# A change to a kernel

A Trainium2 kernel in raw Bass. Each change is traced through the code before it is run; then its result is given, and at the end why.

## The inputs

From the reference program:

~~~python
D_MODEL = 2048
BATCH = 1
SEQ = 256
DEPTH = 1
CHUNK = 64
D_MIX = D_MODEL
D_LRU = D_MIX // 2
D_POOL = D_MIX - D_LRU
LRU_HEADS = 16
LRU_HEAD_DIM = D_LRU // LRU_HEADS
CONV_WIDTH = 4
LRU_C = 8.0
POOL_WINDOWS = (2, 4, 8, 16)
POOL_GROUPS = len(POOL_WINDOWS)
POOL_GROUP_DIM = D_POOL // POOL_GROUPS
D_FF = ((8 * D_MODEL + 3 * 256 - 1) // (3 * 256)) * 256
N_MOD = 6
EPS = 1e-6
N_HEADS_MLA = 8
Q_LORA_RANK = 512
KV_LORA_RANK = 512
QK_NOPE_DIM = 128
QK_ROPE_DIM = 64
QK_HEAD_DIM = QK_NOPE_DIM + QK_ROPE_DIM
V_HEAD_DIM = 128
MLA_WIDTH = N_HEADS_MLA * V_HEAD_DIM
N_HEADS_SB = 8
SB_HEAD_DIM = 128
SB_WIDTH = N_HEADS_SB * SB_HEAD_DIM
D_FF_2 = -(-8 * D_MODEL // (3 * 256)) * 256
D_IN = Q_LORA_RANK + KV_LORA_RANK + QK_ROPE_DIM + 3 * SB_WIDTH + 2 * D_MODEL
Q_BLOCK = 128
ROPE_THETA = 10000.0
_drawn_inputs = setup_inputs
def setup_inputs(seed=0):
    out = dict(first_inputs(seed))
    for name, value in second_inputs(seed + 1).items():
        if name != "x":
            out[name + "_2"] = value
    return out
def setup_inputs(seed=0):
    import zlib
    import numpy as np
    out = dict(_drawn_inputs(seed))
    spreads = {}
    factors = {'g_norm_mix': 3.612,
     'b_conv': 4.468,
     'b_rg_a': 8.0,
     'b_rg_i': 8.0,
     'ls_pool': 2.705,
     'g_norm_ffn': 3.661,
     'g_norm1_2': 7.178,
     'g_norm2_2': 4.204,
     'g_q_latent_2': 8.0,
     'g_kv_latent_2': 8.0,
     'g_q_head_2': 8.0,
     'g_k_head_2': 8.0}
    for name, (base, spread) in spreads.items():
        noise = np.random.default_rng([zlib.crc32(name.encode()), seed]).standard_normal(out[name].shape)
        drawn = base * np.exp(spread * noise) if base else spread * noise
        out[name] = __import__('jax').numpy.asarray(drawn.astype(out[name].dtype))
    for name, factor in factors.items():
        out[name] = (out[name] * factor).astype(out[name].dtype)
    return out
~~~

## The kernel

This version passes the check below. Parts that the changes do not touch are left out, as marked.

~~~python
import numpy as np
from contextlib import ExitStack
import concourse.bass as bass
from concourse import mybir
F32 = mybir.dt.float32
F32R = mybir.dt.float32r
I32 = mybir.dt.int32
ALU = mybir.AluOpType
ACT = mybir.ActivationFunctionType
AX_X = mybir.AxisListType.X
T = 256
D = 2048
P = 128
KT = D // P
D_FF = 5632
# ... lines 16 to 18 left out
COLS = 512
ADA_COLS = 1024
NF = D_FF // COLS
# ... lines 22 to 35 left out
ND = NF - 1
# ... lines 37 to 45 left out
def native_before(s):
    return sum(max(0, min(s, last) - first) for first, last in NATIVE)
# ... lines 48 to 66 left out
POOL_LO = (2 * U_FFN2 + 64, 2 * U_FFN2 + 64 + 24 * (NF - 5))
def on_pool(s):
    return POOL_LO[0] <= s < POOL_LO[1] and (s - POOL_LO[0]) % 3 == 2
# ... lines 70 to 80 left out
class Count:
    def __init__(self):
        self.at, self.start, self.per, self.turn = 0, 0, 0, None
    def enter(self, turn, per):
        self.start, self.per, self.turn = self.at, per, turn
    def leave(self, turns):
        assert self.at - self.start == self.per, (self.at - self.start, self.per)
        self.at, self.per = self.start + self.per * turns, 0
    def value(self, more=0, times=1, over=1):
        n = (self.at + more) // over * times
        if not self.per:
            return n
        assert self.per % over == 0
        return self.turn * (self.per // over * times) + n
class Counts:
    def __init__(self):
        self.unit, self.sub = Count(), Count()
        self.A, self.B, self.C = Count(), Count(), Count()
        self.ada, self.ada_group = Count(), Count()
        self.gate, self.hid = Count(), Count()
        self.quad, self.chain = Count(), Count()
        self.lows, self.pool_lows = Count(), Count()
        self.all = dict(unit=self.unit, sub=self.sub, A=self.A, B=self.B, C=self.C, ada=self.ada,
                        ada_group=self.ada_group, gate=self.gate, hid=self.hid, quad=self.quad, chain=self.chain,
                        lows=self.lows, pool_lows=self.pool_lows)
    def enter(self, turn, **per):
        for name, count in self.all.items():
            count.enter(turn, per.get(name, 0))
    def leave(self, turns):
        for count in self.all.values():
            count.leave(turns)
# ... lines 112 to 118 left out
def build(nc, x, c_rows, positions, rows_src, weights, ada_w, base_const, att_const, rg_a, rg_i, w_pool, out):
    w_in, w_out, w_gate, w_up, w_down, w_in2, w_uq, w_ukv, w_pa, w_pb, w_out2, w_ffin2, w_ffout2 = weights
    with ExitStack() as ctx:
# ... lines 122 to 146 left out
        YF = place("YF", [P, KT, T])
        RAW = [place(f"RAW{i}", [P, 4, COLS]) for i in range(4)]
        WHI = [place(f"WHI{i}", [P, 2, COLS], F32R) for i in range(2)]
        WLO = [place(f"WLO{i}", [P, 2, COLS], F32R) for i in range(2)]
        WHI.append(WHI2)
        WLO.append(WLO2)
# ... lines 153 to 189 left out
        BAND = [yf[:, WIDE * n:WIDE * (n + 1)] for n in range(5)]
        LEFT, RIGHT = ([yf[:, 5 * WIDE + 272 * n + at:5 * WIDE + 272 * n + at + w] for n in range(4)]
                       for at, w in ((0, 144), (144, 128)))
        POOLED = [YF[:, 12:16, :], R[:, 16:20, :]]
        FT = [tiles(48 + 2 * n, 2).rearrange("p (a b) -> p a b", a=4) for n in range(4)]
        GT_ROW, GF_ROW = tiles(24, 8), tiles(32, 8)
        TMP = tiles(40, 4).rearrange("p (a b) -> p a b", a=2)
        JUNK = [tiles(44, 2), tiles(46, 2)]
        GAINED = [tiles(56 + 4 * n, 4).rearrange("p (a b) -> p a b", a=2) for n in range(2)]
        SS, RS, MS = SM[:, 32:48], SM[:, 48:52], SM[:, 52:56]
        RS1, TOTAL = SM[:, 48:50], SM[:, 56:58]
        SUM8 = SM[:, 16:24]
        TINY = SM[:, 63:64]
        SUMS = SS.rearrange("p (g t n) -> p g t n", g=2, t=2)
        chunk = lambda t, n: t[:, :, n * 512:(n + 1) * 512]
        row = lambda t, n: t[:, n * 512:(n + 1) * 512].rearrange("p (a b) -> p a b", a=1).to_broadcast([P, 2, 512])
        KR = lambda hp, a: 28 + 2 * (hp % 2) + a
        gf_at = COL["g_norm_final"]
        gf_row = next(src for block_at, r, n, c0, c1, src in rows_src if (block_at * P + r, n) == (gf_at, KT))\
            .rearrange("(o r) n -> o (r n)", o=1)
# ... lines 210 to 216 stand in the diff
        ada_op, ada_red, ada_bias = sem("ada_op"), sem("ada_red"), sem("ada_bias")
        yf_quad, h_hi, h_quad = sem("yf_quad"), sem("h_hi"), sem("h_quad")
        xhat, x_turned, xt_in, mc_done = sem("xhat"), sem("x_turned"), sem("xt_in"), sem("mc_done")
        ft_in, h_tb, x_half = sem("ft_in"), sem("h_tb"), sem("x_half")
        ft_two, h_two = sem("ft_two"), sem("h_two")
        act_chain, dve_chain, pool_chain = sem("act_chain"), sem("dve_chain"), sem("pool_chain")
        mix_w, base_in, c_in, con_in, pos_in, rows_in, x_rows = (
            sem(n) for n in ("mix_w", "base_in", "c_in", "con_in", "pos_in", "rows_in", "x_rows"))
        c_t, prm_t, prm_ready, praw_zero, cact = (
            sem(n) for n in ("c_t", "prm_t", "prm_ready", "praw_zero", "cact"))
        sq_ready, ms_ready, rt_ready = (sem(n) for n in ("sq_ready", "ms_ready", "rt_ready"))
        x_step, x_gained, gf_in = sem("x_step"), sem("x_gained"), sem("gf_in")
        row_mm, row_ev, row_out, gt_row = sem("row_mm"), sem("row_ev"), sem("row_out"), sem("gt_row")
        gate_done, up_done, hid_t, hid_hi, hid_lo = (
            sem(n) for n in ("gate_done", "up_done", "hid_t", "hid_hi", "hid_lo"))
        conv_step, lam_done, c8_done, rg_mm, rg_sig, a_done, tanh_done, gelu_done, m2_done, root_done = (
            sem(n) for n in ("conv_step", "lam_done", "c8_done", "rg_mm", "rg_sig", "a_done", "tanh_done",
                             "gelu_done", "m2_done", "root_done"))
        conv_first, ix_done = sem("conv_first"), sem("ix_done")
        bands, pooled_mm, pooled, pool_mm, pool_ev = (
            sem(n) for n in ("bands", "pooled_mm", "pooled", "pool_mm", "pool_ev"))
        lat_sq, lat_ss, lat_ms, lat_rt, lat_ev, ang_done, trig_done = (
            sem(n) for n in ("lat_sq", "lat_ss", "lat_ms", "lat_rt", "lat_ev", "ang_done", "trig_done"))
        lat_folded, hd_folded = sem("lat_folded"), sem("hd_folded")
        z_mm, z_dve, z_act, sp_done, u_mm, w_dve, a_act, y_mm, y_ev = (
            sem(n) for n in ("z_mm", "z_dve", "z_act", "sp_done", "u_mm", "w_dve", "a_act", "y_mm", "y_ev"))
        hd_sq, hd_ss, hd_ms, hd_rt, rope_in, rope_swap, hd_scaled = (
            sem(n) for n in ("hd_sq", "hd_ss", "hd_ms", "hd_rt", "rope_in", "rope_swap", "hd_scaled"))
        s_mm, s_dve, p_act, p_dve, pt_mm, pt_ev, o_mm, o_ev = (
            sem(n) for n in ("s_mm", "s_dve", "p_act", "p_dve", "pt_mm", "pt_ev", "o_mm", "o_ev"))
        s_out = sem("s_out")
        tiny_set = sem("tiny_set")
        m_turned = sem("m_turned")
        ctx.enter_context(nc.allow_non_contiguous_dma("column blocks of the weights"))
        block = ctx.enter_context(nc.Block())
        @block.sync
        def _(sp):
            c = Counts()
            def slot_free():
                last = 2 * (c.unit.at - 4)
                if any(first <= last < end for first, end in NATIVE):
                    sp.wait_ge(pe_sub, last + 2)
                elif last >= 0:
# ... lines 260 to 266 stand in the diff
                slot = slot_free()
                sp.dma_start(RAW[slot][:, :, :], w[:, bass.ds(k, 4), bass.ds(col, COLS)]).then_inc(raw_in[slot], 16)
            def group(w, col, kq=4):
                for q in range(kq):
                    load(w, 4 * q, col)
            def row_to_dram(k):
                sp.wait_ge(row_ev, k + 1)
                sp.dma_start(row_dram[k:k + 1, :].rearrange("o (r n) -> (o r) n", n=P), ROW16[:, :]).then_inc(row_out, 16)
            def row_from_dram(k, freed, value):
                sp.wait_ge(freed, value)
                sp.wait_ge(row_out, 16 * (k + 1))
                sp.dma_start(GT_ROW, row_dram[k:k + 1, :].to_broadcast([P, D])).then_inc(gt_row, 16)
            def ffn(k, wg, gcol, wu, ucol, wd):
                def gate_up(i):
                    group(wg, gcol + i * COLS)
                    group(wu, ucol + i * COLS)
                def down(i):
                    for n in range(4):
                        load(wd, i * 4, n * COLS)
                gate_up(0)
                gate_up(1)
                down(0)
                if k == 3:
                    for i in range(2, NF - 2):
                        gate_up(i)
                        down(i - 1)
                else:
                    with sp.Fori(2, NF - 2) as i:
                        c.enter(i - 2, unit=12)
                        gate_up(i)
                        down(i - 1)
                    c.leave(NF - 4)
                gate_up(NF - 2)
                row_to_dram(k)
                for n in range(4):
                    load(wd, (NF - 3) * 4, n * COLS)
                    if n == 0:
                        row_from_dram(k, x_step, 4 * k)
                gate_up(NF - 1)
                for f, n in DOWN_LAST:
                    load(wd, (NF - 2 + f) * 4, n * COLS)
            sp.dma_start(BASE[:, :], base_const).then_inc(base_in, 16)
            for n, source in enumerate(c_rows):
                sp.dma_start(CRAW[16 * n:16 * n + 16, :], source).then_inc(c_in, 16)
            for tb in range(2):
                sp.dma_start(X[:, tb, :], x[tb * P:(tb + 1) * P, :]).then_inc(x_rows, 16)
            sp.wait_ge(ada_op, 4)
# ... lines 314 to 330 left out
            with sp.Fori(0, 2) as i:
                c.enter(i, unit=8)
                group(w_in2, OFF + i * 1024)
                group(w_in2, OFF + 512 + i * 1024)
            c.leave(2)
            slot = slot_free()
            dst = RAW[slot][:, :, :].rearrange("p a (b n) -> p (a b) n", n=P)
            for half in (0, 64):
                sp.dma_start(dst[:, :, half:half + 64], w_in2[:, :, 1024:1088]).then_inc(raw_in[slot], 16)
            row_to_dram(2)
            with sp.Fori(3, 7) as i:
                c.enter(i - 3, unit=8)
                group(w_in2, OFF + i * 1024)
                group(w_in2, OFF + 512 + i * 1024)
            c.leave(4)
            def heads(w, per, at, n, first, count):
                slot = slot_free()
                for k in range(4):
                    sp.dma_start(RAW[slot][:, k, :].rearrange("p (h n) -> p h n", n=n),
                                 w[:, k, :].rearrange("p (h m) -> p h m", m=per)[:, first:first + count, at:at + n])\
                        .then_inc(raw_in[slot], 16)
# ... lines 352 to 358 left out
            with sp.Fori(0, 2) as i:
                c.enter(i, unit=4)
                group(w_pb, i * 2 * COLS, 2)
                group(w_pb, i * 2 * COLS + COLS, 2)
            c.leave(2)
# ... lines 364 to 371 left out
            assert c.unit.at == N_UNITS
            for n in range(4):
                for tb in range(2):
                    if n < 3 or tb:
                        sp.wait_ge(x_step, 12 + n + 1)
                    else:
                        sp.wait_ge(x_half, 4)
                    sp.dma_start(out[tb * P:(tb + 1) * P, n * 512:(n + 1) * 512], X[:, tb, n * 512:(n + 1) * 512])\
                        .then_inc(s_out, 16)
            sp.wait_ge(s_out, 8 * 16)
        EXTRA = {U_KPE: 1, **{U_LAT + n: 3 for n in range(7)}}
        def landed(eng, c):
            n = c.unit.at
            extra = sum(v for u, v in EXTRA.items() if u % 4 == n % 4 and u <= n)
            eng.wait_ge(raw_in[n % 4], c.unit.value(0, times=16, over=4) + 16 * (1 + extra))
        @block.gpsimd
        def _(pool):
            c = Counts()
            def ada(layer, col):
                for k in range(KT):
                    if layer == 0:
                        slot = ada_slot(c.ada.at)
                        if slot >= 8 and ada_uses(c.ada.at) == 0:
# ... lines 395 to 397 left out
                    else:
                        slot = c.ada.at % 4
                        pool.wait_ge(ada_op, c.ada.value(-3))
                    pool.dma_start(ADA[slot], ada_w[layer][:, k, bass.ds(col, ADA_COLS)])\
                        .then_inc(ada_in[slot], 16)
                    c.ada.at += 1
            def ada_quad(q):
                for k in range(KT):
                    slot = c.ada.at % 8
                    if c.ada.at >= 8:
                        pool.wait_ge(ada_op, c.ada.value(-7))
                    pool.dma_start(ADA[slot].rearrange("p (w n) -> p w n", w=2),
                                   ada_w[0][:, k, :].rearrange("p (w n) -> p w n", w=6)[:, 0:2, q * 512:(q + 1) * 512])\
                        .then_inc(ada_in[slot], 16)
# ... lines 412 to 419 left out
            for n, w in enumerate((rg_a, rg_i)):
                dst = tiles(48 + 4 * n, 4).rearrange("p (t j) -> p t j", j=P)
                for half in range(2):
                    pool.dma_start(dst[64 * half:64 * half + 64, :, 64 * half:64 * half + 64], w[half])\
                        .then_inc(mix_w, 16)
            pool.dma_start(tiles(56, 8).rearrange("p (g n) -> p g n", n=T), w_pool).then_inc(mix_w, 16)
            for b in (4, 5, 6, 7, 8, 9, 10, 11):
                ada(0, b * ADA_COLS)
            pool.wait_ge(x_step, 4)
            pool.dma_start(GF_ROW, gf_row.to_broadcast([P, D])).then_inc(gf_in, 16)
            with pool.Fori(0, 10) as i:
                c.enter(i, ada=KT)
                ada(1, i * ADA_COLS)
            c.leave(10)
            pool.wait_ge(ada_op, c.ada.value())
            pool.dma_start(CON, att_const).then_inc(con_in, 16)
            pool.dma_start(tiles(73, 1).bitcast(I32), positions.to_broadcast([P, T])).then_inc(pos_in, 16)
            pool.wait_ge(free["B"], B_PROJ + 2)
            for g in (10, 11):
                ada(1, g * ADA_COLS)
            def lows(n):
                for s in range(n):
# ... lines 442 to 456 stand in the diff
            def step(ins):
                c.chain.at += 1
                ins.then_inc(act_chain, 1)
                act.wait_ge(act_chain, c.chain.value())
            def hi(n=1):
                for _ in range(n):
                    half, slot = c.sub.at % 2, c.unit.at % 4
                    j, deep = ring(c.sub.at)
                    if half == 0:
                        landed(act, c)
                    if c.sub.at >= 26:
# ... lines 468 to 473 stand in the diff
                act.wait_ge(pe_sub, c.sub.value(-2))
                nc.scalar.activation(dst, flat(pair), func).then_inc(free[pair], 1)
            def split(waits, src=YF, first=0):
                for q, (s, v) in enumerate(waits, first):
                    act.wait_ge(s, v)
                    nc.scalar.activation(H[:, 4 * q:4 * q + 4, 0:T], src[:, 4 * q:4 * q + 4, :], ACT.Copy)\
                        .then_inc(h_hi, 1)
            def split_merged(n):
                act.wait_ge(m_turned, n + 1)
                nc.scalar.activation(H[:, 4 * MERGED[n]:4 * MERGED[n] + 4, 0:T], four("D"), ACT.Copy).then_inc(h_hi, 1)
            squared = Count()
            def squares(n, ready, value):
                act.wait_ge(ready, value)
                if squared.at:
                    act.wait_ge(sq_ready, squared.value())
                squared.at += 1
                for tb in range(2):
                    ins = nc.scalar.activation(JUNK[tb], X[:, tb, n * 512:(n + 1) * 512], ACT.Square,
                                               accum_out=SS[:, 4 * tb + n:4 * tb + n + 1])
                ins.then_inc(sq_ready, 1)
# ... lines 494 to 515 left out
            def root(k, tb):
                act.wait_ge(ms_ready, 2 * k + tb)
                nc.scalar.activation(RS[:, 2 * tb:2 * tb + 2], MS[:, 2 * tb:2 * tb + 2], ACT.Sqrt, scale=1.0 / D)\
# ... lines 519 to 521 left out
            def affine_first(q):
                act.wait_ge(mc_done, q + 1)
                for t in range(4):
                    at = 4 * q + t
                    ins = nc.scalar.activation(XT[q][:, t, :], XT[q][:, t, :], ACT.Identity, scale=MC[:, at:at + 1],
                                               bias=MOD[:, at:at + 1])
                ins.then_inc(h_hi, 1)
            def affine(k, n, shift, pairs):
# ... lines 530 to 533 left out
                for t in range(4):
                    if n in (0, 2) and t == 2:
                        ins.then_inc(ft_two, 1)
                    ins = nc.scalar.activation(FT[n % 4][:, t, :], PAIR[pairs[q % 2]][:, tb, t * P:(t + 1) * P],
                                               ACT.Identity, scale=MC[:, 4 * q + t:4 * q + t + 1],
# ... lines 539 to 561 left out
            def gate_row(k):
# ... lines 563 to 565 left out
                nc.scalar.activation(ROW16[:, :], MISC[0:KT, 0:P], ACT.Copy).then_inc(row_ev, 1)
            def win_body(tile, skip=0, before=ACT.Copy, func=ACT.Copy):
# ... lines 568 to 573 left out
                        copy_out("A", at(0), func)
            def ffn(k, skip, final=False):
                def gate():
                    act.wait_ge(pe_sub, c.sub.value(-2))
                    if c.gate.at:
                        act.wait_ge(hid_t, c.gate.value())
                    nc.scalar.activation(G, flat("A"), ACT.Silu).then_inc(gate_done, 1)
                    c.gate.at += 1
                def hidden(dst=HID):
                    act.wait_ge(hid_t, c.hid.value(1))
                    nc.scalar.activation(dst[:, :, 0:T], four("B"), ACT.Copy).then_inc(hid_hi, 1)
                    c.hid.at += 1
                def body(skip=0, subs=24, previous=True, rows=False):
                    for s in range(skip, subs):
                        hi()
                        if s == 6 and previous:
                            hidden()
                        if s == 10:
                            gate()
                        if s == 8 and rows:
# ... lines 594 to 603 stand in the diff
                    hi()
                    if s == 0 and final:
                        root_table(1)
                    if s == 4:
                        hidden(HID_LAST)
                    if s in (9, 11) and final:
                        squares((s - 9) // 2, x_step, 4 + (s - 9) // 2 + 1)
                    if s in (10, 12) and final:
                        squares_gained((s - 10) // 2)
                    if s == 14 and final:
                        squares(2, x_step, 4 + 3)
                    if s == 15 and final:
                        squares_gained(2)
            act.wait_ge(c_t, 1)
            nc.scalar.activation(CA[:, :], MISC[:, 0:32], ACT.Silu).then_inc(cact, 1)
            for block_at, r, n, c0, c1, src in rows_src:
                if block_at == BLOCKS - 1:
                    act.wait_ge(praw_zero, 1)
                act.dma_start(PRAW[r:r + n, block_at, c0:c1], src).then_inc(rows_in, 16)
            for n in range(4):
                squares(n, x_rows, 32)
            rms(0)
            for q in range(4):
                act.wait_ge(x_turned, q + 1)
                nc.scalar.activation(XT[q], four("DC"[q % 2]), ACT.Copy).then_inc(xt_in, 1)
# ... lines 629 to 632 left out
            step(nc.scalar.activation(soft, soft, ACT.Exp, scale=-1.0))
# ... lines 634 to 636 left out
            c.unit.at, c.sub.at = 12, 24
            def conv_first_tap(t):
                nc.scalar.activation(R[:, 24 + t, :], R[:, t, :], ACT.Identity, scale=tap(3, t),
# ... lines 640 to 646 left out
            def pooled_out(n):
                act.wait_ge(pooled_mm, n + 1)
                nc.scalar.activation(POOLED[n], four("C"), ACT.Copy).then_inc(pooled, 1)
            def pool_out(n):
                for t in range(4):
                    act.wait_ge(pool_mm, 4 * n + t // 2 * 2 + 2)
                    at = COL["ls_pool"] + 4 * n + t
                    nc.scalar.activation(YF[:, 8 + 4 * n + t, :], four("C")[:, t, :], ACT.Copy, scale=PRM[:, at:at + 1])\
# ... lines 655 to 657 left out
            nc.scalar.activation(tiles(0, 4), flat("A"), ACT.Copy).then_inc(free["A"], 1)
            hi(2)
            act.wait_ge(pe_sub, 22)
            nc.scalar.activation(tiles(4, 4), flat("B"), ACT.Copy).then_inc(free["B"], 1)
# ... lines 662 to 666 left out
            for s in range(2, 24):
                hi()
                if s == 2:
                    nc.scalar.activation(tiles(16, 4), flat("C"), ACT.Copy).then_inc(free["C"], 1)
# ... lines 671 to 677 left out
                if s in (17, 18):
                    act.wait_ge(c8_done, 1)
                    act.wait_ge(rg_sig, 8)
                    for t in range(4 * (s - 17), 4 * (s - 17) + 4):
                        nc.scalar.activation(R[:, t, :], R[:, 32 + t, :], ACT.Exp, scale=SM[:, t:t + 1])\
# ... lines 683 to 687 left out
                if s in (21, 22):
                    act.wait_ge(a_done, 8)
                    for t in range(4 * (s - 21), 4 * (s - 21) + 4):
                        nc.scalar.activation(R[:, 32 + t, :], R[:, 32 + t, :], ACT.Tanh, scale=SM[:, t:t + 1])\
# ... lines 692 to 696 left out
            nc.scalar.activation(tiles(12, 4), flat("A"), ACT.Copy).then_inc(free["A"], 1)
            act.wait_ge(m2_done, 1)
            nc.scalar.activation(tiles(32, 8), tiles(48, 8), ACT.Sqrt, scale=-1.0).then_inc(root_done, 1)
# ... lines 700 to 706 left out
            c.unit.at, c.sub.at = U_FFN1, 2 * U_FFN1
# ... lines 708 to 734 left out
            for s in range(16):
# ... lines 736 to 744 left out
                if s == 8:
                    act.wait_ge(tiny_set, 1)
                    act.wait_ge(lat_ss, 1)
                    nc.scalar.activation(YF[:, 8:10, :], MISC.rearrange("p (a b) -> p a b", a=2), ACT.Ln, bias=TINY,
                                         scale=1.0 / 512).then_inc(lat_ms, 1)
                if s == 10:
                    act.wait_ge(lat_ms, 1)
                    nc.scalar.activation(YF[:, 8:10, :], YF[:, 8:10, :], ACT.Exp, scale=-0.5).then_inc(lat_rt, 1)
            hi(2)
            copy_out("B", tiles(20, 4))
            for hp in range(4):
                for s in range(16):
                    hi()
                    if s == 1 and hp == 0:
                        act.wait_ge(pe_sub, c.sub.value(-2))
                        nc.scalar.activation(KPE, PAIR["C"][:, 0, 0:T], ACT.Copy).then_inc(free["C"], 1)
# ... lines 761 to 765 left out
                    if s == 4:
                        step(nc.scalar.activation(tiles(81, 3), tiles(81, 3), ACT.Exp, scale=-1.0))
                    if s == 5:
                        nc.scalar.activation(tiles(81, 3), tiles(81, 3), ACT.Ln, bias=1.0).then_inc(z_act, 1)
                    if s == 7 and hp == 1:
                        act.wait_ge(lat_ev, 1)
                        nc.scalar.activation(HQ[:, :, 0:T], R[:, 0:4, :], ACT.Copy).then_inc(h_hi, 1)
# ... lines 773 to 781 left out
                    if s == 15:
                        act.wait_ge(y_mm, hp + 1)
                        nc.scalar.activation(yf[:, (8 + 2 * hp) * T:(10 + 2 * hp) * T], PAIR["C"][:, 0, :], ACT.Copy)\
# ... lines 785 to 795 left out
            def head_log(hp):
# ... lines 797 to 799 left out
                nc.scalar.activation(tiles(78 if hp else 73, 4), flat("CCAA"[hp]), ACT.Ln, bias=TINY, scale=1.0 / 192)\
                    .then_inc(hd_ms, 1)
            def head_exp(hp):
# ... lines 803 to 805 left out
                nc.scalar.activation(tiles(73, 4), tiles(78 if hp else 73, 4), ACT.Exp, scale=-0.5).then_inc(hd_rt, 1)
# ... lines 807 to 833 left out
            for hp in range(4):
                if hp in (0, 3):
                    hi()
                if hp == 0:
                    act.wait_ge(pe_sub, 2 * (U_LAT + 7))
                    nc.scalar.activation(tiles(LAT[6][1], 4), flat(LAT[6][0]), ACT.Copy).then_inc(free[LAT[6][0]], 1)
# ... lines 840 to 851 left out
                nc.scalar.activation(SC, PAIR["B"][:, :, 0:384], ACT.Copy).then_inc(pt_ev, 1)
# ... lines 853 to 858 left out
                nc.scalar.activation(yf[:, 2 * hp * T:(2 * hp + 2) * T], MISC, ACT.Copy).then_inc(o_ev, 1)
# ... lines 860 to 873 left out
            assert c.unit.at == N_UNITS
        @block.vector
        def _(dve):
# ... lines 877 to 881 left out
            def lo(n=1):
                for _ in range(n):
                    half, slot = c.sub.at % 2, c.unit.at % 4
                    j, _ = ring(c.sub.at)
                    if not on_pool(c.sub.at):
                        dve.wait_ge(hi_done, c.sub.value(1) - native_before(c.sub.at))
                        nc.vector.tensor_tensor(WLO[j][:, :, :], RAW[slot][:, 2 * half:2 * half + 2, :],
                                                WHI[j][:, :, :].bitcast(F32), ALU.subtract).then_inc(lo_done, 1)
                    c.sub.at += 1
                    c.unit.at += half
            def ada(kt, layer, acc=ACC):
                if layer == 0:
                    slot = ada_slot(c.ada.at)
                    dve.wait_ge(ada_in[slot], 16 * ada_uses(c.ada.at) + 16)
                else:
                    slot = c.ada.at % 4
                    dve.wait_ge(ada_in[slot], c.ada.value(4 * ada_uses(ADA_2) + 4 - ADA_2, times=16, over=4))
                scalar = CA[:, 16 * layer + kt:16 * layer + kt + 1]
                if kt == 0:
                    if c.ada_group.at:
                        dve.wait_ge(ada_red, c.ada_group.value())
                    ins = nc.vector.tensor_scalar(acc, ADA[slot], scalar, None, ALU.mult)
                else:
                    dve.wait_ge(ada_op, c.ada.value())
                    ins = nc.vector.scalar_tensor_tensor(acc, ADA[slot], scalar, acc, ALU.mult, ALU.add)
# ... lines 907 to 914 left out
            def ada_end():
                dve.wait_ge(ada_red, c.ada_group.value(1))
                if c.ada_group.at < 4:
                    q = c.ada_group.at
                    quad = lambda t: t[:, 0:32].rearrange("p (w n) -> p w n", w=2)[:, :, 4 * q:4 * q + 4]
                    nc.vector.tensor_tensor(quad(MOD), SMALL[:, 0:8].rearrange("p (w n) -> p w n", w=2), quad(PRM), ALU.add)\
# ... lines 921 to 923 left out
                at = c.ada_group.value(0, times=8)
                step(nc.vector.tensor_reduce(SUM8, flat("D").rearrange("p (a b) -> p a b", a=8), AX_X, ALU.add))
                nc.vector.tensor_tensor(MOD[:, bass.ds(at, 8)], SUM8, PRM[:, bass.ds(at, 8)], ALU.add)\
                    .then_inc(ada_bias, 1)
                c.ada_group.at += 1
            def split(n_quads=4, src=YF, first=0):
                for q in range(first, first + n_quads):
                    c.quad.at += 1
                    dve.wait_ge(h_hi, c.quad.value())
                    nc.vector.tensor_tensor(H[:, 4 * q:4 * q + 4, T:2 * T], src[:, 4 * q:4 * q + 4, :],
                                            H[:, 4 * q:4 * q + 4, 0:T].bitcast(F32), ALU.subtract).then_inc(h_quad, 1)
            def split_merged(n):
# ... lines 936 to 938 left out
                nc.vector.tensor_tensor(H[:, quad, T:2 * T], four("D"), H[:, quad, 0:T].bitcast(F32), ALU.subtract)\
                    .then_inc(h_quad, 1)
            def mean_squares(k, squares):
                dve.wait_ge(sq_ready, squares)
                step(nc.vector.tensor_reduce(RS1, SS[:, 0:8].rearrange("p (a b) -> p a b", a=2), AX_X, ALU.add))
                nc.vector.tensor_scalar(RS1, RS1, 1.0 / D, EPS, ALU.mult, ALU.add).then_inc(ms_ready, 1)
            def modulation(gain, scale, groups, more=None):
                dve.wait_ge(ada_bias, groups)
                ins = nc.vector.scalar_tensor_tensor(MC[:, :], MOD[:, scale:scale + 16], 1.0, PRM[:, gain:gain + 16],
                                                     ALU.add, ALU.mult)
# ... lines 949 to 960 left out
            def split_affine(q):
# ... lines 962 to 964 left out
                nc.vector.tensor_tensor(H[:, 4 * q:4 * q + 4, T:2 * T], XT[q],
                                        H[:, 4 * q:4 * q + 4, 0:T].bitcast(F32), ALU.subtract).then_inc(h_quad, 1)
# ... lines 967 to 969 left out
            def add_gated(k, n):
                nc.vector.tensor_tensor(chunk(X, n), TMP, chunk(X, n), ALU.add).then_inc(x_step, 1)
                dve.wait_ge(x_step, 4 * k + n + 1)
            def last_half(pair, k, tb, freed, end):
# ... lines 974 to 984 left out
                ins = nc.vector.tensor_tensor(X[:, tb, 1536:2048], TMP[:, tb, :], X[:, tb, 1536:2048], ALU.add)
# ... lines 986 to 996 left out
            def stats(k, tb, squares):
                dve.wait_ge(sq_ready, squares + tb)
                ms = MS[:, 2 * tb:2 * tb + 2]
                if k == 2:
                    step(nc.vector.tensor_reduce(ms, SUMS[:, :, tb, :], AX_X, ALU.add))
                    step(nc.vector.tensor_scalar(ms[:, 0:1], ms[:, 0:1], EPS * D, None, ALU.add))
                    ins = nc.vector.scalar_tensor_tensor(ms[:, 1:2], ms[:, 0:1], EPS, ms[:, 1:2], ALU.mult, ALU.add)
                else:
                    step(nc.vector.tensor_reduce(TOTAL[:, tb:tb + 1], SS[:, 4 * tb:4 * tb + 4], AX_X, ALU.add))
                    ins = nc.vector.tensor_scalar(ms, TOTAL[:, tb:tb + 1].to_broadcast([P, 2]), EPS * D, None, ALU.add)
# ... lines 1007 to 1014 left out
            def h_piece(k, n, first=0, end=4):
# ... lines 1016 to 1022 left out
                nc.vector.tensor_tensor(H[:, quad, T + tb * P:T + (tb + 1) * P], FT[n % 4][:, first:end, :],
                                        H[:, quad, cols].bitcast(F32), ALU.subtract)\
# ... lines 1025 to 1068 left out
            def ffn(k, a_free, c_free, skip, layers):
                def product(back=2):
                    dve.wait_ge(pe_sub, c.sub.value(-back))
                    dve.wait_ge(gate_done, c.hid.value(1))
                    nc.vector.tensor_tensor(G, flat("B"), G, ALU.mult).then_inc(up_done, 1)
                def hidden(dst=HID):
                    dve.wait_ge(hid_hi, c.hid.value(1))
                    nc.vector.tensor_tensor(dst[:, :, T:2 * T], four("B"), dst[:, :, 0:T].bitcast(F32), ALU.subtract)\
                        .then_inc(hid_lo, 1)
                    c.hid.at += 1
                def add_down(n, back=2):
                    dve.wait_ge(pe_sub, c.sub.value(-back))
                    pair = "AC"[n % 2]
                    nc.vector.tensor_tensor(chunk(yt, n), PAIR[pair][:, :, :], chunk(yt, n), ALU.add)\
# ... lines 1083 to 1086 left out
                def fold_add(n):
                    step(nc.vector.tensor_tensor(chunk(X, n), TMP, chunk(X, n), ALU.add))
# ... lines 1089 to 1101 left out
                def body(skip=0, subs=24, up=True, previous=True, layer=None):
                    for s in range(subs):
                        if s >= skip:
                            lo()
                        if s == 1 and up:
                            product(10 if previous else 2)
                        if s in (0, 2) and previous:
                            add_down(2 + s // 2, 3)
                        if s == 6 and up:
                            hidden()
                        if s in (20, 22):
                            add_down((s - 20) // 2, 3)
                        if layer is not None:
                            ada_beside(layer, s, subs)
                body(skip=skip, subs=16, up=False, previous=False)
                step(nc.vector.memset(yf, 0.0))
                body(previous=False, layer=layers[0])
                body(layer=layers[0])
                with dve.Fori(3, NF - 2) as i:
                    beside = layers[1] is not None
                    c.enter(i - 3, unit=12, sub=24, hid=1, ada=KT * beside, ada_group=1 * beside, chain=1 * beside)
                    body(layer=layers[1])
                c.leave(NF - 5)
                body(layer=layers[1])
# ... lines 1126 to 1155 left out
            def modulation_quad(q):
# ... lines 1157 to 1160 left out
                nc.vector.scalar_tensor_tensor(MC[:, at], MOD[:, 16 + 4 * q:20 + 4 * q], 1.0, PRM[:, gain:gain + 4], ALU.add,
                                               ALU.mult).then_inc(mc_done, 1)
            def window_bands():
# ... lines 1164 to 1166 left out
                for g in range(4):
                    s = 1 << g
                    step(nc.vector.tensor_tensor(BAND[g + 1][:, 16:], BAND[g][:, 16:], BAND[g][:, 16 - s:WIDE - s], ALU.add))
                for g in range(4):
                    first = BASE[:, INV + 16 * g:INV + 16 * g + 16]
                    for out_, w in ((RIGHT[g], P), (LEFT[g], 144)):
                        step(nc.vector.scalar_tensor_tensor(out_, BAND[g + 1][:, 16:16 + w], 1.0 / (2 << g),
                                                            BAND[0][:, 16:16 + w], ALU.mult, ALU.subtract))
                    step(nc.vector.tensor_tensor(LEFT[g][:, 0:16], BAND[g + 1][:, 16:32], first, ALU.mult))
                    ins = nc.vector.tensor_tensor(LEFT[g][:, 0:16], LEFT[g][:, 0:16], ident[:, 0:16], ALU.subtract)
# ... lines 1177 to 1179 left out
            for g in range(4):
                for kt in range(KT):
# ... lines 1182 to 1193 left out
                    if g == 2 and kt == 12:
                        dve.wait_ge(lam_done, 1)
                        step(nc.vector.scalar_tensor_tensor(SM[:, 0:8], PRM[:, COL["lru_lambda"]:COL["lru_lambda"] + 8],
                                                            0.0, SM[:, 8:16], ALU.min, ALU.subtract))
# ... lines 1198 to 1200 left out
            c.unit.at, c.sub.at = 12, 24
# ... lines 1202 to 1207 left out
            def convolution(t):
                dve.wait_ge(conv_first, t + 1)
                for n, j in enumerate((2, 1, 0)):
# ... lines 1211 to 1213 left out
                    nc.vector.scalar_tensor_tensor(R[:, 24 + t, s:T], R[:, t, 0:T - s], tap(j, t), R[:, 24 + t, s:T],
                                                   ALU.mult, ALU.add).then_inc(conv_step, 1)
# ... lines 1216 to 1230 left out
            nc.vector.scalar_tensor_tensor(tiles(48, 8), tiles(48, 8), 1.0, tiles(32, 8), ALU.add, ALU.mult)\
# ... lines 1232 to 1239 left out
            for t in range(8):
                ins = nc.vector.tensor_tensor_scan(R[:, 24 + t, :], R[:, t, :], R[:, 40 + t, :], 0.0, ALU.mult, ALU.add)
# ... lines 1242 to 1265 left out
            c.unit.at, c.sub.at = U_FFN1, 2 * U_FFN1
# ... lines 1267 to 1280 left out
            for s in range(16):
                lo()
                ada_beside(1, s, 16)
                if s == 6:
                    dve.wait_ge(lat_sq, 2)
                    half = YF[:, 0:8, :].rearrange("p (n h t) c -> p n h (t c)", n=2, h=2)
                    step(nc.vector.tensor_tensor(half[:, :, 0, :], half[:, :, 0, :], half[:, :, 1, :], ALU.add))
                    nc.vector.tensor_tensor(YF[:, 0:5:4, :], YF[:, 0:5:4, :], YF[:, 1:6:4, :], ALU.add)\
# ... lines 1289 to 1304 left out
            def angle(n):
# ... lines 1306 to 1312 left out
                step(nc.vector.tensor_scalar(turns, ang, float(1 / (2 * np.pi)), quarter, ALU.mult, ALU.add))
                step(nc.vector.tensor_copy(whole, turns))
                step(nc.vector.tensor_copy(turns, whole))
                step(nc.vector.scalar_tensor_tensor(r, turns, -c1, ang, ALU.mult, ALU.add))
                step(nc.vector.scalar_tensor_tensor(r, turns, -c2, r, ALU.mult, ALU.add))
                step(nc.vector.scalar_tensor_tensor(r, turns, -c3, r, ALU.mult, ALU.add))
                step(nc.vector.tensor_scalar(r, r, shift, 3.1415925, ALU.add, ALU.min))
                nc.vector.tensor_scalar(r, r, -3.1415925, None, ALU.max).then_inc(ang_done, 1)
            both = lambda at: CON[:, at:at + 384].rearrange("p (a b) -> p a b", a=1).to_broadcast([P, 2, 384])
            for hp in range(4):
                for s in range(16):
                    lo()
                    if s == 2:
# ... lines 1326 to 1328 left out
                        nc.vector.tensor_tensor(three(78), three(78), both(SB_NEG), ALU.add).then_inc(z_dve, 1)
                    if s == 6:
# ... lines 1331 to 1333 left out
                        nc.vector.scalar_tensor_tensor(tiles(84, 3), tiles(78, 3), 0.0, tiles(81, 3), ALU.max, ALU.add)\
                            .then_inc(sp_done, 1)
                    if s == 9:
                        dve.wait_ge(u_mm, hp + 1)
                        nc.vector.tensor_tensor(three(84), three(78), PS[3][:, :, 0:384], ALU.subtract)\
                            .then_inc(w_dve, 1)
                    if s == 8 and hp == 1:
                        c.quad.at += 1
                        dve.wait_ge(h_hi, c.quad.value())
                        nc.vector.tensor_tensor(HQ[:, :, T:2 * T], R[:, 0:4, :], HQ[:, :, 0:T].bitcast(F32),
                                                ALU.subtract).then_inc(h_quad, 1)
# ... lines 1345 to 1361 left out
            def fold_squares(hp):
                dve.wait_ge(hd_sq, 1 + 3 * (hp + 1))
                for nope, rope, rows in ((78, 80, slice(0, 64)), (79, 80, slice(64, P)), (81, 77, slice(0, 64)),
                                         (82, 77, slice(64, P))):
                    ins = nc.vector.tensor_tensor(R[rows, nope, :], R[rows, rope, :], R[rows, nope, :], ALU.add)
# ... lines 1367 to 1374 left out
            def rope_scaled(hp):
                dve.wait_ge(rope_swap, hp + 2)
                for n, tile in ((0, KPE), (1, R[:, 16 + hp, :])):
# ... lines 1378 to 1381 left out
                    step(nc.vector.tensor_tensor(tile, tile, R[:, 86, :], ALU.add))
# ... lines 1383 to 1405 left out
            for hp in range(4):
                dve.wait_ge(s_mm, hp + 1)
                step(nc.vector.scalar_tensor_tensor(SC, PAIR["A"][:, :, 0:384], 192 ** -0.5, both(MLA_NEG), ALU.mult,
                                                    ALU.add))
# ... lines 1410 to 1443 left out
            def merge_a_added(n):
# ... lines 1445 to 1447 left out
                nc.vector.tensor_tensor(chunk(yt, g), ga(g).rearrange("p (a b) -> p a b", a=2),
                                        tiles(48 + 4 * g, 4).rearrange("p (a b) -> p a b", a=2), ALU.add)\
# ... lines 1450 to 1466 left out
            for g in range(4):
                for s in range(8):
                    if g or s >= 4:
                        lo()
                    if g == 0 and s == 4:
                        split_merged(3)
                    if g and s == 1:
                        residual("BA"[g % 2], 2, g - 1, (A_PROJ if g % 2 else B_PROJ) + 1 + g // 3)
            modulation(COL["g_norm2_2"], mod_at(1, 4), 22)
            boundary("B", 3, B_PROJ + 2, 21)
            ffn(3, A_END, C_END, 6, (1, None))
            end = c.sub.value()
            for tb in range(2):
                last_half("C", 3, tb, C_END, end)
            assert c.unit.at == N_UNITS
        @block.tensor
        def _(pe):
            c = Counts()
            def mm(o, a, b, start, stop=False):
                return nc.tensor.matmul(o, a, b, start=start, stop=stop, skip_group_check=True)
# ... lines 1487 to 1493 stand in the diff
                    c.lows.at += 1
            def sub(pair, src, k0, first, last, kind="W", counted=True):
                (j, _), used, o = ring(c.sub.at), c.all[pair], PAIR[pair]
                low_ready()
                if first and used.at:
                    pe.wait_ge(free[pair], used.value())
                for k in range(8 if kind == "K" else 0):
                    kk, n = k0 + k, slice(k % 4 * P, (k % 4 + 1) * P)
                    mm(o[:, 0, 0:T], WHI[j][:, k // 4, n], src[:, kk, 0:T], first and k == 0)
                    mm(o[:, 0, 0:T], WHI[j][:, k // 4, n], src[:, kk, T:2 * T], False)
                    ins = mm(o[:, 0, 0:T], WLO[j][:, k // 4, n], src[:, kk, 0:T], False, last and k == 7)
                for k in range(0 if kind == "K" else 2):
                    kk, begin, end = k0 + k, first and k == 0, last and k == 1
                    if kind == "W":
                        for t in range(4):
                            dst, n = o[:, t // 2, (t % 2) * T:(t % 2 + 1) * T], slice(t * P, (t + 1) * P)
                            mm(dst, WHI[j][:, k, n], src[:, kk, 0:T], begin and t % 2 == 0)
                            mm(dst, WHI[j][:, k, n], src[:, kk, T:2 * T], False)
                            ins = mm(dst, WLO[j][:, k, n], src[:, kk, 0:T], False, end)
                    if kind == "T":
                        for tb in range(2):
                            hi_x = src[:, kk, tb * P:(tb + 1) * P]
                            lo_x = src[:, kk, T + tb * P:T + (tb + 1) * P]
                            mm(o[:, tb, :], hi_x, WHI[j][:, k, :], begin)
                            mm(o[:, tb, :], lo_x, WHI[j][:, k, :], False)
                            ins = mm(o[:, tb, :], hi_x, WLO[j][:, k, :], False, end)
# ... lines 1520 to 1522 left out
            def by_tokens(pair, src, k0, first, before=lambda tb: None, middle=lambda: None,
# ... lines 1524 to 1527 left out
                for tb in range(2):
                    before(tb)
                    for i in range(2):
# ... lines 1531 to 1536 left out
                        for k in range(2):
# ... lines 1538 to 1540 left out
                            mm(o[:, tb, :], hi_x, WHI[js[i]][:, k, :], first and i + k == 0)
                            mm(o[:, tb, :], lo_x, WHI[js[i]][:, k, :], False)
                            ins = mm(o[:, tb, :], hi_x, WLO[js[i]][:, k, :], False, not first and i + k == 2)
# ... lines 1544 to 1590 left out
            def ada_sum(acc=ACC):
                pe.wait_ge(ada_op, c.ada_group.value(1, times=KT))
# ... lines 1593 to 1598 left out
            def ada_turn(acc=ACC):
                pe.wait_ge(ada_op, c.ada_group.value(1, times=KT))
# ... lines 1601 to 1630 left out
            def row_turn(k, gate, groups):
# ... lines 1632 to 1634 left out
                nc.tensor.transpose(MISC[0:KT, 0:P], MOD[:, gate:gate + KT], ident).then_inc(row_mm, 1)
# ... lines 1636 to 1643 left out
            def raw_of(sub):
                unit = sub // 2
                pe.wait_ge(raw_in[unit % 4], 16 * (unit // 4) + 16)
                return RAW[unit % 4][:, sub % 2 * 2:sub % 2 * 2 + 2, :]
# ... lines 1648 to 1681 left out
            def ffn(k, beside, gate_at):
                def hid_turn(more=1):
                    pe.wait_ge(up_done, c.hid.value(more))
# ... lines 1685 to 1689 left out
                def gate(then={}, **more):
                    group("A", kind="T", counted=False, then=then, **more)
                    c.gate.at += 1
                def up(**more):
                    if c.gate.at > 1:
                        pe.wait_ge(hid_lo, c.gate.value(-1))
                    group("B", kind="T", counted=False, **more)
                def down(ada_after=None, then=lambda n: {}):
                    pe.wait_ge(hid_lo, c.hid.value(1))
                    pe.wait_ge(gate_done, c.gate.value())
# ... lines 1700 to 1702 left out
                    c.hid.at += 1
                previous = {3: hid_turn}
                gate(turned=(k, "DC"))
                up()
                gate(previous)
                up()
                down(ada_after=0)
                gate(previous)
                up()
                down(ada_after=0)
                with pe.Fori(3, NF - 2) as i:
                    pooled_lows = 8 if k == 3 else 0
                    c.enter(i - 3, sub=24, A=2, C=2, hid=1, gate=1, ada_group=1 * beside, lows=24 - pooled_lows,
                            pool_lows=pooled_lows)
                    gate(previous)
                    up()
                    down(ada_after=0 if beside else None)
                c.leave(NF - 5)
                gate({3: hid_turn, 5: lambda: row_turn(k, gate_at, c.ada_group.value())})
# ... lines 1722 to 1724 left out
                gate(previous)
                up()
                pe.wait_ge(gate_done, c.gate.value())
                for at, (f, n) in enumerate(DOWN_LAST):
                    if at in (0, 2):
                        pe.wait_ge(hid_lo, c.hid.value(1 + f))
# ... lines 1731 to 1738 left out
                c.hid.at += 2
# ... lines 1740 to 1992 left out
    for at in (0, 2 * P):
# ... lines 1994 to 2002 left out
~~~

## The check

Each version is built for the chip and then run in the instruction-level simulator with its race detector on. The run must end, and the outputs must be finite and agree with the reference within bounds. A version can fail by a data race, a semaphore race, a deadlock, NaN or inf, wrong values, a read of memory that it has not written, or a refusal by the build. The simulator fills memory that was never written with NaN and refuses most reads of bytes that still belong to an earlier tile.

## Change 1, to the kernel above

~~~diff
--- before.py
+++ after.py
@@ -210,7 +210,7 @@
         sem = lambda n: ctx.enter_context(nc.semaphore(n))
         raw_in = [sem(f"raw_in{i}") for i in range(4)]
         hi_done, lo_done, pe_sub = sem("hi_done"), sem("lo_done"), sem("pe_sub")
-        lo_pool = sem("lo_pool")
+        lo_pool, neg_done = sem("lo_pool"), sem("neg_done")
         pe_tb = sem("pe_tb")
         free = {p: sem(f"free_{p}") for p in "ABC"}
         ada_in = [sem(f"ada_in{i}") for i in range(16)]
@@ -260,7 +260,7 @@
                     pooled_lows = pool_before(last + 2)
                     sp.wait_ge(lo_done, c.unit.value(-3, times=2) - native_before(last) - pooled_lows)
                     if pooled_lows:
-                        sp.wait_ge(lo_pool, pooled_lows)
+                        sp.wait_ge(lo_pool, 16 * pooled_lows)
                 c.unit.at += 1
                 return (c.unit.at - 1) % 4
             def load(w, k, col):
@@ -442,15 +442,13 @@
                     if on_pool(c.sub.at):
                         half, slot = c.sub.at % 2, c.sub.at // 2 % 4
                         j, _ = ring(c.sub.at)
-                        pool.wait_ge(hi_done, c.sub.value(1) - native_before(c.sub.at))
-                        pool.tensor_tensor(WLO[j][:, :, :], RAW[slot][:, 2 * half:2 * half + 2, :],
-                                           WHI[j][:, :, :].bitcast(F32), ALU.subtract).then_inc(lo_pool, 1)
+                        pool.wait_ge(neg_done, c.pool_lows.value(1))
+                        pool.dma_start(WLO[j][:, :, :].bitcast(F32), RAW[slot][:, 2 * half:2 * half + 2, :], accum_op=ALU.add)\
+                            .then_inc(lo_pool, 16)
+                        c.pool_lows.at += 1
                     c.sub.at += 1
             c.sub.at = 2 * U_FFN2 + 64
-            with pool.Fori(3, NF - 2) as i:
-                c.enter(i - 3, sub=24)
-                lows(24)
-            c.leave(NF - 5)
+            lows(24 * (NF - 5))
         @block.scalar
         def _(act):
             c = Counts()
@@ -468,6 +466,9 @@
                         act.wait_ge(pe_sub, c.sub.value(1 - deep))
                     nc.scalar.activation(WHI[j][:, :, :], RAW[slot][:, 2 * half:2 * half + 2, :], ACT.Copy)\
                         .then_inc(hi_done, 1)
+                    if on_pool(c.sub.at):
+                        nc.scalar.activation(WLO[j][:, :, :], RAW[slot][:, 2 * half:2 * half + 2, :], ACT.Copy, scale=-1.0)\
+                            .then_inc(neg_done, 1)
                     c.sub.at += 1
                     c.unit.at += half
             def copy_out(pair, dst, func=ACT.Copy):
@@ -594,10 +595,11 @@
                             gate_row(k)
                 body(skip=skip, subs=16, previous=False)
                 body()
-                with act.Fori(2, NF - 2) as i:
-                    c.enter(i - 2, unit=12, sub=24, hid=1, gate=1)
+                body()
+                with act.Fori(3, NF - 2) as i:
+                    c.enter(i - 3, unit=12, sub=24, hid=1, gate=1)
                     body()
-                c.leave(NF - 4)
+                c.leave(NF - 5)
                 body(rows=True)
                 body(subs=16)
                 for s in range(16):
@@ -1487,7 +1489,7 @@
             def low_ready(more=0):
                 at = c.sub.at + more
                 if on_pool(at):
-                    pe.wait_ge(lo_pool, c.pool_lows.value(1))
+                    pe.wait_ge(lo_pool, c.pool_lows.value(1, times=16))
                     c.pool_lows.at += 1
                 else:
                     pe.wait_ge(lo_done, c.lows.value(1))
~~~

### Trace

1. The diff, in order.
 - Adds semaphore `neg_done` beside `lo_pool`.
 - SP `slot_free`: the `lo_pool` threshold becomes `16 * pooled_lows`; it guards the RAW slots.
 - Pool: the subtract into `WLO[j]` becomes an accumulating DMA from RAW, waiting `neg_done` and adding 16 to `lo_pool`; `c.pool_lows` is counted; the six-trip Fori becomes `lows(24 * (NF - 5))`.
 - ACT `hi`: on pooled subs, a second ACTIVATE writes -RAW to `WLO[j]` and increments `neg_done`.
 - ACT `ffn`: one body is peeled off, so the Fori runs from 3 with `c.leave(NF - 5)`.
 - PE `low_ready`: `value(1, times=16)`.

2. Index ranges. `D_FF = 5632` and `COLS = 512` give `NF = 11`. `POOL_LO` spans offsets 64 to 207 from `2 * U_FFN2`, 144 subs, with on_pool at offsets 66, 69, ..., 207. That is 48 subs, 8 per 24. Does the ACT loop meet them with a static `c.sub.at`? Bodies before the loop cover 16 + 24 + 24 = 64 subs (the skipped ones are issued earlier), so the loop starts at offset 64. Its traced subs are 64 to 87, pooled at 66, 69, ..., 87. Since 24 is a multiple of 3, each of the six trips has the same residues; the last trip is 184 to 207, pooled at 186, ..., 207. The later bodies begin at 208, outside the range. The start at 2 would have traced 40 to 63; the peel removes that. For k == 1 the subs lie in an earlier range, so no extra ACTIVATE is traced.

3. ACT counters. `c.enter(i - 3, unit=12, sub=24, hid=1, gate=1)` against one body: 24 `hi`, 12 units, one `hidden`, one `gate`; the assertion in `leave` holds. Turn 0 at i=3 adds 0, turn 5 at i=8 adds 120 subs. The peeled body has i=2's values: gate count 1 at entry, hid count 0, so `hidden` waits for `hid_t` at 1 and `gate` waits for `hid_t` at 1, as old turn 0 gave. Total trips, 1 + 6, equal the former 7. RAW slot: 12 units is a multiple of 4, so the slot is invariant.

4. `neg_done`. ACT adds 1 per pooled sub: 1 at offset 66, 2 at 69, 48 at 207. Pool's `c.pool_lows` starts at 0 with `per` 0, so `value(1)` gives 1, 2, ..., 48. The removed Fori leaves `c.sub.at` absolute, and `slot = c.sub.at // 2 % 4` follows each unit. At offset 66 the unit is U_FFN2+33, half 0, the same unit ACT traces. Counts agree.

5. `lo_pool` values. Each DMA adds 16. PE first trip: `(at+1)*16` = 16, 32, ..., 128; turn 1 adds 8*16 = 128, so its first wait is 144; the last trip ends at 768, the 48th DMA. SP unrolls i for k == 3, so its threshold is static: 16 times the number of pooled subs through the unit's end. Agreement holds with both readers.

6. Can two of these DMAs be in flight and fill one count together? The Trainium skill's page "DMA: Bandwidth & Descriptors" warns that two in-flight DMAs on one semaphore can satisfy the first one's wait before it has landed. Pool itself waits only for `neg_done`, not for its previous DMA. Take n at offset 66 and n+1 at 69. ACT increments `neg_done` for 69 only after `act.wait_ge(pe_sub, c.sub.value(1 - deep))`. With a ring of three (`WHI` and `WLO` have two entries plus one appended), that is a wait for offset count 69+1-3 = 67, meaning PE finished sub 66. PE's sub 66 had waited in `low_ready` for all 16 increments of n. Hence DMA n is complete before ACT writes for 69 and before n+1 is issued. A depth of two would be stricter still. The same chain holds across a trip, 87 to 90. The body of `ring` is left out; the printed list of three buffers and the period of three support depth 3. The count is serial, so SP's 16-multiples are also met by definite increments.

7. Who writes `WLO[j]` before the DMA reads it? ACT's new ACTIVATE, signalled by its own completion increment, then Pool's `wait_ge(neg_done, ...)`. Is ACT's write safe against older readers? The same `pe_sub` wait precedes it in `hi`, and matmuls reading `WLO[j]` belong to the sub whose completion it awaits. The older writer of `WLO[j]` was awaited by that PE sub. DVE does not write on a pooled sub. DVE's next write of that ring entry after the region waits for `hi_done`, which itself follows the PE wait. An accumulate loses another write landing in between, but no other writer exists in that interval.

8. RAW lifetime. ACT reads RAW for WHI, reads it again for the negative, and the DMA reads it third. `landed(act, c)` at half 0 covers the load; the DMA inherits it through `neg_done`. SP reloads the slot four units later after `lo_pool >= 16 * pooled_lows` and `lo_done`. The DMA's completion implies both ACT reads, as it waited for the second, which follows the first on ACT; for an unpooled sub `lo_done` implies the `hi` read. Does WHI completion still matter to PE on a pooled sub? PE waits only for `lo_pool`. Formerly Pool waited for `hi_done`. Now the chain is WHI ACTIVATE, then negative ACTIVATE, then `neg_done`; the skill's PSUM page calls the ScalarE queue strict FIFO, and the second ACTIVATE is issued after the first. The increment for sub s therefore follows WHI's ACTIVATE in the same queue.

9. Values. ACT writes the negative into an F32R tile: the rounding of -RAW equals minus the rounding of RAW, thus -WHI, scale -1.0 being exact. Adding RAW in fp32 gives RAW - WHI, the former low part. The DMA writes through `bitcast(F32)`, without F32R rounding; the residual is already small and any last-bit difference is far below the bounds.

10. Legality. Accumulate needs SWDGE, and this DMA is issued from `pool`. Source and destination are both float32 after the bitcast, so no cast occurs. Shapes are both [128, 2, 512] in SBUF, dim 0 the partitions, contiguous 4 KiB per partition. A builder rule about the producer of F32R matmul operands is not something the Trainium skill states; that stays a residual risk.

11. Deadlock. Negative ACTIVATE s sits directly behind hi s, with no new wait. DMA s needs only that. PE s needs DMA s. ACT at s+3 needs PE s. SP's reload needs the DMA of four units back. Pool is at `lows` after the same earlier work as before. No edge points backwards.

12. Weighing: the riskiest new access is the accumulating DMA into `WLO[j]` under one shared semaphore; `act.wait_ge(pe_sub, c.sub.value(1 - deep))` ahead of the `neg_done` increment serialises it. What remains is ring depth out of view and the unrounded F32R producer. The forecast is a pass.

Verdict before the run: it passes the check (chance of passing: 73 in 100).

### Result

The version passed the check. It also gave the right result on a Trainium2 chip.

## Why change 1 passed

A near version deadlocked:

~~~text
DeadlockException: Deadlock detected!
simulate(): machine quiescent with 32 timeline(s) still parked — deadlock:
  core 0 I-15010: parked on SemWait { wait: SyncWait { sync_type: semaphore, id: 107, ant_name: Some("lo_pool"), wait_mode: sem_ge_reg, wait_value: None, wait_reg: Some("PE_tmp_15007") }, receive_overhead_ns: 29 }
  core 0 I-1652: parked on SemWait { wait: SyncWait { sync_type: semaphore, id: 108, ant_name: Some("neg_done"), wait_mode: sem_ge_imm, wait_value: Some(1), wait_reg: None }, receive_overhead_ns: 8 }
[cut]
~~~

From that version to this one:

~~~diff
--- before.py
+++ after.py
@@ -596,8 +596,9 @@
                 body(skip=skip, subs=16, previous=False)
                 body()
-                with act.Fori(2, NF - 2) as i:
-                    c.enter(i - 2, unit=12, sub=24, hid=1, gate=1)
+                body()
+                with act.Fori(3, NF - 2) as i:
+                    c.enter(i - 3, unit=12, sub=24, hid=1, gate=1)
                     body()
-                c.leave(NF - 4)
+                c.leave(NF - 5)
                 body(rows=True)
                 body(subs=16)
~~~

The weakest place is `if on_pool(c.sub.at)` inside ACT's `hi`. It is a Python test made once, while the loop body is traced, so the trace position decides whether any negating ACTIVATE exists. `on_pool` holds for every third sub, 66, 69, ..., 207, of the offsets 64 to 207 from `2 * U_FFN2`, and nowhere else. With `act.Fori(3, NF - 2)` after the extra `body()`, the traced body stands at offsets 16 + 24 + 24 = 64 to 87. Its eight pooled subs repeat in all six trips, giving 48 `neg_done` increments for Pool's 48 waits.

The near version traced its loop at `act.Fori(2, NF - 2)`, offsets 40 to 63. No sub there is pooled, and after the seven trips the count is already 208, past the range. No increment of `neg_done` was emitted at all.

The message shows this: one instruction is parked on `neg_done` with `wait_value: Some(1)`, the first of Pool's waits. Another is parked on `lo_pool` through `PE_tmp_15007`, PE's wait inside its own Fori for a DMA that Pool never issued. The other 30 timelines are cut, so their places are not shown. The deciding rule, that Python conditions are fixed at tracing, comes from the code; the message confirms it.

The trace in hindsight. The forecast was right. Step 2 decided it: the start at 2 "would have traced 40 to 63".

Step 3 is false in "gate count 1 at entry, hid count 0". Two bodies precede the peeled one, so within one `ffn` the entry counts are gate 2 and hid 1, and both waits on `hid_t` ask for 2, with earlier `ffn` counts added. The conclusion of seven trips stands.

Step 6 guessed the depth from "the period of three", since `ring` is left out. Step 8 took WHI's completion order from a page sentence about strict FIFO queues. The race detector accepted both orders, and the chip run gave the right result. The build also settles step 10's doubt about an F32R operand produced by the DMA.

To carry over. When a handshake is added under a Python condition on a loop-carried position, check that every engine's hardware loop is traced at positions where the condition matches on all trips, and count the increments against the waits.
